# A change to a kernel

A Trainium2 kernel in Tile for eight cores. Each change is traced through the code before it is run; then its result is given, and at the end why.

## The inputs

From the reference program:

~~~python
D_MODEL = 1024
BATCH = 1
SEQ = 1024
DEPTH = 1
ATTN_W = D_MODEL // 2
N_ATTN_HEADS = 8
HEAD_DIM = ATTN_W // N_ATTN_HEADS
POOL_W = D_MODEL - ATTN_W
POOL_WINDOWS = (2, 4, 8, 16)
POOL_C = POOL_W // len(POOL_WINDOWS)
IN_COLS = 3 * ATTN_W + N_ATTN_HEADS + POOL_W
D_FF = 2816
CONV_W = 3
Q_BLOCK = 128
EPS = 1e-6
kernel_name = "hybrid_fox_pool_convffn_adaln"
_drawn_inputs = setup_float32
def setup_float32(seed: int = 0) -> dict:
    key = jax.random.key(0)
    ks = jax.random.split(key, 18)
    f32 = jnp.float32
    nrm = lambda k, shape, s: jax.random.normal(k, shape, f32) * s
    return {
        "x": nrm(ks[0], (BATCH, SEQ, D_MODEL), 1.0),
        "c": nrm(ks[1], (BATCH, D_MODEL), 1.0),
        "mod_w": nrm(ks[2], (DEPTH, D_MODEL, 6 * D_MODEL), 0.5 * D_MODEL ** -0.5),
        "mod_b": nrm(ks[3], (DEPTH, 6 * D_MODEL), 0.02),
        "norm1_g": 1.0 + nrm(ks[4], (DEPTH, D_MODEL), 0.02),
        "norm2_g": 1.0 + nrm(ks[5], (DEPTH, D_MODEL), 0.02),
        "w_in": nrm(ks[6], (DEPTH, D_MODEL, IN_COLS), D_MODEL ** -0.5),
        "b_f": jax.random.uniform(ks[7], (DEPTH, N_ATTN_HEADS), f32, 1.0, 6.0),
        "pool_w": nrm(ks[8], (DEPTH, len(POOL_WINDOWS), POOL_C, POOL_C), POOL_C ** -0.5),
        "pool_scale": 1.0 + nrm(ks[9], (DEPTH, POOL_W), 0.1),
        "w_out": nrm(ks[10], (DEPTH, ATTN_W + POOL_W, D_MODEL), (ATTN_W + POOL_W) ** -0.5),
        "ffn_up": nrm(ks[11], (DEPTH, D_MODEL, 2 * D_FF), D_MODEL ** -0.5),
        "ffn_conv_w": nrm(ks[12], (DEPTH, CONV_W, 2 * D_FF), CONV_W ** -0.5),
        "ffn_conv_b": nrm(ks[13], (DEPTH, 2 * D_FF), 0.02),
        "ffn_down": nrm(ks[14], (DEPTH, D_FF, D_MODEL), D_FF ** -0.5),
        "final_g": 1.0 + nrm(ks[15], (D_MODEL,), 0.02),
    }
def setup_float32(seed=0):
    import zlib
    import numpy as np
    out = dict(_drawn_inputs(seed))
    spreads = {}
    factors = {'norm1_g': 8.0, 'norm2_g': 8.0, 'pool_scale': 3.004, 'ffn_conv_b': 8.0, 'final_g': 2.855}
    for name, (base, spread) in spreads.items():
        noise = np.random.default_rng([zlib.crc32(name.encode()), seed]).standard_normal(out[name].shape)
        drawn = base * np.exp(spread * noise) if base else spread * noise
        out[name] = __import__('jax').numpy.asarray(drawn.astype(out[name].dtype))
    for name, factor in factors.items():
        out[name] = (out[name] * factor).astype(out[name].dtype)
    return out
def setup_inputs():
    return {k: jnp.asarray(v).astype(jnp.bfloat16) for k, v in setup_float32(0).items()}
~~~

## The kernel

This version passes the check below.

~~~python
import numpy as np
import ml_dtypes
from concourse import mybir
import concourse.bass as bass
from concourse.replica_groups import get_cc_xor_peer_info
BF = mybir.dt.bfloat16
F32 = mybir.dt.float32
A = mybir.AluOpType
AF = mybir.ActivationFunctionType
AX = mybir.AxisListType
G8 = [list(range(8))]
ALL = ("core_a", "core_b", "hbm")
NEG = -1.0e30
EPS = 1e-6
FT = ((0, 128), (128, 128), (256, 96))
def input_shard_spec():
    return {
        "w_out": (None, None, "core_a"),
        "ffn_down": (None, None, "core_a"),
        "final_g": ("core_a",),
    }
def _tables():
    k = np.arange(128)
    eye = np.eye(128, dtype=np.float32)
    sb = np.zeros((128, 384), np.float32)
    sb[:, 0:128] = eye
    sb[:, 128:256] = np.where(k[None, :] > k[:, None], NEG, 0.0)
    sb[:, 256:384] = np.where(k[:, None] > k[None, :], NEG, 0.0)
    sf = np.zeros((128, 384), np.float32)
    sf[:, 0:128] = eye
    sf[:, 128:256] = (k[:, None] <= k[None, :])
    sf[:, 256:384] = 1.0
    pb = np.zeros((8, 128, 272), np.float32)
    pf = np.zeros((8, 128, 10), np.float32)
    for r in range(8):
        w = (2, 4, 8, 16)[r // 2]
        d = k[None, :] - k[:, None]
        inside = (d >= 0) & (d < w)
        pb[r, :, 0:128] = inside / float(w) - eye
        pb[r, :, 128:256] = inside / np.minimum(k + 1, w)[None, :] - eye
        d2 = (k[None, :16] + 128) - k[:, None]
        pb[r, :, 256:272] = (d2 < w) / float(w)
        pf[r, :, 0] = 1.0 - r // 4
        pf[r, :, 1] = r // 4
        pf[r, :, 2 + r % 4] = 1.0
        pf[r, :, 6 + r % 4] = 1.0
    return sb.astype(ml_dtypes.bfloat16), sf, pb.astype(ml_dtypes.bfloat16), pf
def kernel(tc, ins, outs):
    nc = tc.nc
    ET = mybir.EngineType
    with tc.manual_schedule(engines={ET.PE, ET.Activation, ET.DVE, ET.SP, ET.Pool}):
        _body(tc, ins, outs)
def _body(tc, ins, outs):
    nc = tc.nc
    out = outs[0][0]
    n_sb, n_sf, n_pb, n_pf = _tables()
    t_sb = nc.inline_tensor(n_sb)
    t_sf = nc.inline_tensor(n_sf)
    t_pb = nc.inline_tensor(n_pb)
    t_pf = nc.inline_tensor(n_pf)
    SYNC = mybir.DependencyInfo(mybir.DependencyClass.Sync, mybir.DependencyReason.DATA)
    def after(later, earlier):
        tc.add_manual_dep(later.ins, earlier.ins.name, SYNC, reason="load order")
    x = ins["x"][0]
    mod_w = ins["mod_w"][0].rearrange("(k p) f -> p k f", p=128)
    w_in = ins["w_in"][0].rearrange("(k p) f -> p k f", p=128)
    w_out = ins["w_out"][0]
    up = ins["ffn_up"][0].rearrange("(k p) f -> p k f", p=128)
    dma = nc.sync.dma_start
    V, S, P, TE = nc.vector, nc.scalar, nc.gpsimd, nc.tensor
    from contextlib import ExitStack
    with ExitStack() as st:
        sb = st.enter_context(tc.sbuf_pool(name="sb", bufs=1))
        wk = st.enter_context(tc.sbuf_pool(name="wk", bufs=2))
        ps = st.enter_context(tc.psum_pool(name="ps", bufs=1))
        def mm_bank(shape=(128, 512), dtype=F32):
            return ps.tile(list(shape), dtype, name="mm", tag="mm", bufs=8)
        def T(name, shape, dtype=BF, tag=None):
            return sb.tile(list(shape), dtype, name=name, tag=tag or name)
        xn = T("xn", [128, 8, 1024], tag="b16a")
        xv = x.rearrange("(t p) f -> p t f", p=128)
        vec = T("vec", [29, 128])
        mbv = T("mbv", [2, 128])
        cst = T("cst", [128, 384])
        S.dma_start(out=vec[0:8, :], in_=ins["c"][:, :].rearrange("a (k p) -> (a k) p", p=128))
        S.dma_start(out=xn[:, 0, :], in_=xv[:, 0, :])
        S.dma_start(out=vec[8:16, :], in_=ins["norm1_g"][0:1, :].rearrange("a (k p) -> (a k) p", p=128))
        S.preload_act_table_set("natural_log_exp_and_others")
        dma(out=cst[:], in_=t_sb[:, :])
        pid = nc.sync.partition_id()
        mw1 = T("mw1", [128, 8, 256], tag="s4")
        for a in range(2):
            dma(out=mw1[:, 4 * a:4 * a + 4, :], in_=mod_w[:, 4 * a:4 * a + 4, bass.ds(pid * 256, 256)])
        mb = ins["mod_b"][0:1, :]
        dma(out=mbv[:], in_=mb[:, bass.ds(pid * 256, 256)].rearrange("a (k p) -> (a k) p", p=128))
        wvf = T("wvf", [128, 8, 65])
        wvs = T("wvs", [128, 8, 65])
        wus = T("wus", [128, 8, 64])
        wqk = T("wqk", [128, 8, 128])
        bf_b = T("bf_b", [128, 1])
        pwt = T("pwt", [128, 64])
        wug = T("wug", [128, 8, 128], tag="s2a")
        cfs = T("cfs", [128, 384], F32)
        dma(out=xn[:, 1, :], in_=xv[:, 1, :])
        dma(out=wvf[:, :, 0:64], in_=w_in[:, :, bass.ds(pid * 64 + 1024, 64)])
        dma(out=wvf[:, :, 64:65], in_=w_in[:, :, bass.ds(pid + 1536, 1)])
        dma(out=xn[:, 2, :], in_=xv[:, 2, :])
        gate0 = dma(out=xn[:, 3, :], in_=xv[:, 3, :])
        dma(out=bf_b[:], in_=ins["b_f"][0:1, bass.ds(pid, 1)].to_broadcast([128, 1]))
        dma(out=wqk[:, :, 0:64], in_=w_in[:, :, bass.ds(pid * 64, 64)])
        dma(out=wqk[:, :, 64:128], in_=w_in[:, :, bass.ds(pid * 64 + 512, 64)])
        dma(out=cfs[:], in_=t_sf[:, :])
        for t in range(4, 6):
            dma(out=xn[:, t, :], in_=xv[:, t, :])
        dma(out=wug[:], in_=w_in[:, :, bass.ds((pid // 2) * 128 + 1544, 128)])
        dma(out=pwt[:], in_=ins["pool_w"][0][bass.ds(pid // 2, 1), :, bass.ds((pid % 2) * 64, 64)].rearrange("a c d -> (a c) d"))
        for t in range(6, 8):
            dma(out=xn[:, t, :], in_=xv[:, t, :])
        dma(out=vec[24:28, :], in_=mb[:, bass.ds(pid * 512 + 2048, 512)].rearrange("a (k p) -> (a k) p", p=128))
        dma(out=vec[16:24, :], in_=ins["norm2_g"][0:1, :].rearrange("a (k p) -> (a k) p", p=128))
        for a in range(2):
            dma(out=vec[28:29, 64 * a:64 * a + 64], in_=ins["pool_scale"][0:1, bass.ds(pid * 64, 64)])
        cpb = T("cpb", [128, 272])
        dma(out=cpb[:], in_=t_pb[bass.ds(pid, 1), :, :].rearrange("a p f -> (a p) f"))
        cpf = T("cpf", [128, 10], F32)
        dma(out=cpf[:], in_=t_pf[bass.ds(pid, 1), :, :].rearrange("a p f -> (a p) f"))
        mw2 = T("mw2", [128, 8, 512], tag="b8")
        for a in range(2):
            dma(out=mw2[:, 4 * a:4 * a + 4, :], in_=mod_w[:, 4 * a:4 * a + 4, bass.ds(pid * 512 + 2048, 512)])
        wc = T("wc", [128, 8, 512])
        for a in range(2):
            dma(out=wc[64 * a:64 * a + 64, :, :], in_=w_out[512 * a:512 * a + 512, :].rearrange("(r p) f -> p r f", p=64))
        xo = T("xo", [128, 2, 512])
        rbp = pid % 4
        chp = pid // 4
        for h in range(2):
            dma(out=xo[:, h, :], in_=x[bass.ds(rbp * 128 + h * 512, 128), bass.ds(chp * 512, 512)])
        cwn = T("cwn", [8, 352])
        for gv in range(2):
            dma(out=cwn[3 * gv:3 * gv + 3, :], in_=ins["ffn_conv_w"][0][:, bass.ds(pid * 352 + gv * 2816, 352)])
            dma(out=cwn[6 + gv:7 + gv, :], in_=ins["ffn_conv_b"][0:1, bass.ds(pid * 352 + gv * 2816, 352)])
        wup = T("wup", [128, 8, 704])
        for a in range(4):
            for gv in range(2):
                dma(out=wup[:, 2 * a:2 * a + 2, gv * 352:(gv + 1) * 352],
                    in_=up[:, 2 * a:2 * a + 2, bass.ds(pid * 352 + gv * 2816, 352)])
        fgb = T("fgb", [128, 512])
        gate1 = dma(out=fgb[:], in_=ins["final_g"][:].unsqueeze(0).to_broadcast([128, 512]))
        wd = T("wd", [128, 3, 8, 512])
        dv = ins["ffn_down"][0].rearrange("(r c) f -> c r f", c=352)
        for i, (o, m) in enumerate(FT):
            for a in range(4):
                dma(out=wd[0:m, i, 2 * a:2 * a + 2, :], in_=dv[o:o + m, 2 * a:2 * a + 2, :])
        ident, maskS, maskT = cst[:, 0:128], cst[:, 128:256], cst[:, 256:384]
        identf, tri, onesf = cfs[:, 0:128], cfs[:, 128:256], cfs[:, 256:384]
        bandm, band0, bandh = cpb[:, 0:128], cpb[:, 128:256], cpb[:, 256:272]
        sel0, sel1, pmask = cpf[:, 0:1], cpf[:, 1:2], cpf[:, 2:10]
        mixg = [T(f"mixg{h}", [128, 8, 128]) for h in range(2)]
        m2g = T("m2g", [128, 8, 4], F32)
        x1g = [[T(f"x1g{h}{e}", [128, 8, 256]) for e in range(2)] for h in range(2)]
        sqg = [T(f"sqg{h}", [128, 8], F32) for h in range(2)]
        fg = [[T(f"fg{h}{i}", [128, 8, 128]) for i in range(3)] for h in range(2)]
        m1g = T("m1g", [128, 8, 2], F32)
        ygt = T("yg", [128, 2, 8, 258], F32, tag="yg")
        yg = [ygt[:, h] for h in range(2)]
        dsts = [ygt, m1g, m2g, *mixg, *x1g[0], *x1g[1], *sqg, *fg[0], *fg[1]]
        block = tc.collective(replica_groups=G8, shared_outs=[d[:] for d in dsts], sems=16)
        zz = T("zz", [128, 512])
        V.memset(zz[:], 0.0)
        cc = block.__enter__()
        s_m1, s_m2, s_mix0, s_mix1, s_x0, s_x1, s_q0, s_q1, s_y0, s_y1, *s_f = cc.sems
        late = {}
        ones_b = T("ones_b", [128, 1])
        V.memset(ones_b[:], 1.0)
        nhalf = T("nhalf", [128, 4], F32)
        P.memset(nhalf[:], -0.5)
        qa = T("qa", [128, 1024])
        ka = T("ka", [128, 1024])
        va = T("va", [128, 8, 130])
        ONE2 = 1.0 + 16256.0 / 8388608.0
        def fills():
            for t in (qa, ka):
                P.memset(t[64:128, :].bitcast(F32), 0.0)
            P.memset(qa[64:67, :].bitcast(F32), ONE2)
            P.memset(ka[96:98, :].bitcast(F32), ONE2)
            P.memset(va[:, :, 64:65], 1.0)
            P.memset(yg[0], 0.0)
        def gather(dst, src, sem, pattern="R p f -> S p R f"):
            inc = cc.remote_dma_broadcast_einops(dst, src, remote_sem=sem, repeat=pattern)
            cc.wait_inc(sem, inc, acquire=[dst])
        def a2a(dst, src, sem):
            inc = cc.remote_dma_broadcast_einops(dst, src, remote_sem=sem, rearrange="R p S f -> S p R f")
            cc.wait_inc(sem, inc, acquire=[dst])
        def mean_eps(dst, ssq):
            V.tensor_scalar(out=dst, in0=ssq, scalar1=1.0 / 1024.0, scalar2=EPS, op0=A.mult, op1=A.add)
        def warm(n):
            for _ in range(n):
                wp = mm_bank()
                TE.matmul(wp[:], zz[:, 0:128], zz[:], start=True, stop=True)
        warm(3)
        ctp = mm_bank([128, 8], BF)
        TE.transpose(ctp[:], vec[0:8, :], ident[0:8, 0:8])
        cs = T("cs", [128, 8], F32)
        V.tensor_copy(out=cs[:], in_=ctp[:])
        ce = T("ce", [128, 8], F32)
        S.activation(out=ce[:], in_=cs[:], func=AF.Exp, scale=-1.0)
        V.tensor_scalar(out=ce[:], in0=ce[:], scalar1=1.0, scalar2=None, op0=A.add)
        V.reciprocal(out=ce[:], in_=ce[:])
        V.tensor_tensor(out=cs[:], in0=cs[:], in1=ce[:], op=A.mult)
        cact = T("cact", [128, 8, 2])
        V.tensor_copy(out=cact[:, :, 0], in_=cs[:])
        V.tensor_tensor(out=cact[:, :, 1], in0=cs[:], in1=cact[:, :, 0], op=A.subtract)
        def matvec(name, w, n, bias):
            p = mm_bank([128, n, 2])
            for i in range(n):
                for k in range(8):
                    TE.matmul(p[:, i, :], w[:, k, i * 128:(i + 1) * 128], cact[:, k, :], start=(k == 0), stop=(k == 7))
            m = T(name, [128, n], F32)
            V.tensor_tensor(out=m[:], in0=p[:, :, 0], in1=bias, op=A.add)
            return m, V.tensor_tensor(out=m[:], in0=m[:], in1=p[:, :, 1], op=A.add)
        vecT = T("vecT", [128, 29], F32)
        xT = T("xT", [128, 8, 1024], tag="b16b")
        ssx = T("ssx", [128, 8], F32)
        rsx = T("rsx", [128, 8], F32)
        rhl = T("rhl", [128, 8, 2])
        rsb = T("rsb", [128, 1024], F32)
        def x_tmm(t):
            tp = mm_bank([128, 1024], BF)
            for k in range(8):
                TE.transpose(tp[:, k * 128:(k + 1) * 128], xn[:, t, k * 128:(k + 1) * 128], ident)
            return tp
        def x_tev(t, tp):
            dst = xT[:, :, t * 128:(t + 1) * 128]
            src = tp[:].rearrange("p (k f) -> p k f", k=8)
            if t % 2:
                V.tensor_copy(out=dst, in_=src)
            else:
                S.copy(out=dst, in_=src)
        def x_transpose(t):
            x_tev(t, x_tmm(t))
        def x_gram(t):
            x_gram_b(t, x_gram_a(t))
        def x_gram_a(t):
            gp = mm_bank([128, 128])
            for k in range(8):
                v = xT[:, k, t * 128:(t + 1) * 128]
                TE.matmul(gp[:], v, v, start=(k == 0), stop=(k == 7))
            return gp
        def x_gram_b(t, gp):
            junk = wk.tile([128, 128], BF, name="junk")
            V.scalar_tensor_tensor(out=junk[:], in0=gp[:], scalar=1.0, in1=ident, op0=A.mult, op1=A.mult, accum_out=ssx[:, t:t + 1])
        def x_rstd(h):
            b = slice(4 * h, 4 * h + 4)
            mean_eps(rsx[:, b], ssx[:, b])
            S.activation(out=rsx[:, b], in_=rsx[:, b], func=AF.Ln)
            S.activation(out=rsx[:, b], in_=rsx[:, b], func=AF.Exp, scale=-0.5)
        def x_rstd_b(h):
            b = slice(4 * h, 4 * h + 4)
            V.tensor_copy(out=rhl[:, b, 0], in_=rsx[:, b])
            V.tensor_tensor(out=rhl[:, b, 1], in0=rsx[:, b], in1=rhl[:, b, 0], op=A.subtract)
        def x_rbc(h):
            rp = mm_bank()
            for j in range(4):
                for c in range(2):
                    TE.matmul(rp[:, j * 128:(j + 1) * 128], rhl[:, 4 * h + j, c:c + 1].to_broadcast([128, 128]), ident, start=(c == 0), stop=(c == 1))
            S.copy(out=rsb[:, h * 512:(h + 1) * 512], in_=rp[:])
        wuT = T("wuT", [128, 8, 128], tag="s2b")
        def pool_weights():
            tp = mm_bank([128, 1024], BF)
            for k in range(8):
                TE.transpose(tp[:, k * 128:(k + 1) * 128], wug[:, k, :], ident)
            S.copy(out=wuT[:].rearrange("p k f -> p (k f)"), in_=tp[:])
        bu1 = T("bu1", [128, 2])
        bu = T("bu", [128, 64], F32)
        def pool_weights_b():
            bp = mm_bank([128, 1])
            for k in range(8):
                TE.matmul(bp[:], wuT_w(k), sh1[:, k:k + 1], start=(k == 0), stop=(k == 7))
            V.tensor_copy(out=bu1[:, 0:1], in_=bp[:])
            V.tensor_tensor(out=bu1[:, 1:2], in0=bp[:], in1=bu1[:, 0:1], op=A.subtract)
            up_ = mm_bank([128, 8, 64])
            for k in range(8):
                TE.matmul(up_[:, k, :], wuT[:, k, :], pwt[:], start=True, stop=True)
            V.tensor_tensor(out=wus[:], in0=up_[:], in1=a1[:].unsqueeze(2).to_broadcast([128, 8, 64]), op=A.mult)
            bq = mm_bank([128, 64])
            for c in range(2):
                TE.matmul(bq[:], bu1[:, c:c + 1].to_broadcast([128, 128]), pwt[:], start=(c == 0), stop=(c == 1))
            V.tensor_copy(out=bu[:], in_=bq[:])
        def wuT_w(k):
            return wug[:, k, :]
        a1 = T("a1", [128, 8], F32)
        sh1 = T("sh1", [128, 8])
        bqk = T("bqk", [128, 1], F32)
        bq8 = T("bq8", [64, 1], F32)
        bvf = T("bvf", [128, 65], F32)
        def scale_qk():
            bqp = mm_bank([128, 1])
            for k in range(8):
                TE.matmul(bqp[:], wqk[:, k, :], sh1[:, k:k + 1], start=(k == 0), stop=(k == 7))
            V.tensor_copy(out=bqk[:], in_=bqp[:])
            V.tensor_scalar(out=bq8[:], in0=bqk[0:64, :], scalar1=0.125, scalar2=None, op0=A.mult)
            for k in range(8):
                if k % 2:
                    S.mul(out=wqk[:, k, :], in_=wqk[:, k, :], mul=a1[:, k:k + 1])
                else:
                    V.tensor_scalar(out=wqk[:, k, :], in0=wqk[:, k, :], scalar1=a1[:, k:k + 1], scalar2=None, op0=A.mult)
        def scale_vf():
            V.tensor_tensor(out=wvs[:], in0=wvf[:], in1=a1[:].unsqueeze(2).to_broadcast([128, 8, 65]), op=A.mult)
            bvp = mm_bank([128, 65])
            for k in range(8):
                TE.matmul(bvp[:], sh1[:, k:k + 1].to_broadcast([128, 128]), wvf[:, k, :], start=(k == 0), stop=(k == 7))
            V.tensor_copy(out=bvf[:], in_=bvp[:])
            V.tensor_tensor(out=bvf[:, 64:65], in0=bvf[:, 64:65], in1=bf_b[:], op=A.add)
        zf = T("zf", [128, 8], F32)
        lf = T("lf", [128, 9], F32)
        pre = T("pre", [128, 8], F32)
        P.memset(lf[:, 0:1], 0.0)
        fs = T("fs", [128, 8, 3])
        def qk_mm(h):
            tok = slice(h * 512, (h + 1) * 512)
            qp = mm_bank()
            for k in range(8):
                TE.matmul(qp[:], wqk[:, k, :], xT[:, k, tok], start=(k == 0), stop=(k == 7))
            return qp
        def qk_evac(h, qp):
            tok = slice(h * 512, (h + 1) * 512)
            qt = wk.tile([128, 512], F32, name="qt", bufs=1)
            V.tensor_tensor(out=qt[:], in0=qp[:], in1=rsb[:, tok], op=A.mult)
            S.activation(out=qa[0:64, tok], in_=qt[0:64, :], func=AF.Identity, bias=bq8[:], scale=0.125)
            V.tensor_scalar(out=ka[0:64, tok], in0=qt[64:128, :], scalar1=bqk[64:128, :], scalar2=None, op0=A.add)
        def project(t, p, w):
            for k in range(8):
                TE.matmul(p[:, t % 4, :], xT[:, k, t * 128:(t + 1) * 128], w[:, k, :], start=(k == 0), stop=(k == 7))
        def scaled(h, p, name, n):
            z = wk.tile([128, 4, n], F32, name=name, tag="act", bufs=3)
            V.tensor_tensor(out=z[:], in0=p[:, :, 0:n], in1=rsx[:, 4 * h:4 * h + 4].unsqueeze(2).to_broadcast([128, 4, n]), op=A.mult)
            return z
        def vf_evac(h, p):
            b = slice(4 * h, 4 * h + 4)
            z = scaled(h, p, "zv", 65)
            V.tensor_tensor(out=zf[:, b], in0=z[:, :, 64], in1=bvf[:, 64:65].to_broadcast([128, 4]), op=A.add)
            P.tensor_tensor(out=va[:, b, 0:64], in0=z[:, :, 0:64], in1=bvf[:, 0:64].unsqueeze(1).to_broadcast([128, 4, 64]), op=A.add)
        def u_mm(h):
            p = mm_bank([128, 4, 64])
            for t in range(4 * h, 4 * h + 4):
                project(t, p, wus)
            return p
        def u_evac(h, p):
            b = slice(4 * h, 4 * h + 4)
            z = scaled(h, p, "zu", 64)
            P.tensor_tensor(out=va[:, b, 65:129], in0=z[:], in1=bu[:].unsqueeze(1).to_broadcast([128, 4, 64]), op=A.add)
        def forget_a(h):
            b = slice(4 * h, 4 * h + 4)
            mn = wk.tile([128, 4], F32, name="mn")
            na = wk.tile([128, 4], F32, name="na")
            S.activation(out=na[:], in_=zf[:, b], func=AF.Abs)
            V.tensor_scalar(out=mn[:], in0=zf[:, b], scalar1=0.0, scalar2=None, op0=A.min)
            S.activation(out=na[:], in_=na[:], func=AF.Exp, scale=-1.0)
            S.activation(out=na[:], in_=na[:], func=AF.Ln, bias=1.0)
            V.tensor_tensor(out=lf[:, 4 * h + 1:4 * h + 5], in0=mn[:], in1=na[:], op=A.subtract)
            n = 4 * h + 4
            V.tensor_tensor_scan(out=pre[:, 0:n], data0=onesf[:, 0:n], data1=lf[:, 0:n], initial=0.0, op0=A.mult, op1=A.add)
        def forget_b(h):
            b = slice(4 * h, 4 * h + 4)
            fp = mm_bank([128, 4])
            TE.matmul(fp[:], tri, lf[:, 4 * h + 1:4 * h + 5], start=True, stop=False)
            TE.matmul(fp[:], onesf, pre[:, b], start=False, stop=True)
            nf = wk.tile([128, 4], F32, name="nf")
            V.tensor_scalar(out=fs[:, b, 0], in0=fp[:], scalar1=-1.0, scalar2=None, op0=A.mult)
            V.scalar_tensor_tensor(out=nf[:], in0=fp[:], scalar=-1.0, in1=fs[:, b, 0], op0=A.mult, op1=A.subtract)
            V.tensor_copy(out=fs[:, b, 1], in_=nf[:])
            V.tensor_tensor(out=fs[:, b, 2], in0=nf[:], in1=fs[:, b, 1], op=A.subtract)
        def forget_c(h):
            tp = mm_bank()
            for j in range(4):
                TE.matmul(tp[64:67, j * 128:(j + 1) * 128], fs[:, 4 * h + j, :], ident, start=True, stop=True)
            S.copy(out=ka[64:67, h * 512:(h + 1) * 512], in_=tp[64:67, :])
        mix = [T(f"mix{h}", [128, 2, 512]) for h in range(2)]
        mneg = T("mneg", [128, 2, 8], F32)
        mhl = T("mhl", [128, 8, 2])
        pTs = [None, None]
        def pool_part(h):
            pp = mm_bank()
            for j in range(4):
                t = 4 * h + j
                TE.matmul(pp[64:128, j * 128:(j + 1) * 128], va[:, t, 65:129], band0 if t == 0 else bandm, start=True, stop=(t == 0))
                if t > 0:
                    TE.matmul(pp[64:128, j * 128:j * 128 + 16], va[:, t - 1, 65:129], bandh, start=False, stop=True)
            S.activation(out=mix[h][64:128, 0, :], in_=pp[64:128, :], func=AF.Identity, bias=0.0, scale=vecT[64:128, 28:29])
            P.tensor_copy(out=mix[h][64:128, 1, :], in_=mix[h][64:128, 0, :])
        def s_rows(i):
            n = (i + 1) * 128
            for c, c0 in enumerate(range(0, n, 512)):
                c1 = min(n, c0 + 512)
                sn = mm_bank()
                TE.matmul(sn[:, 0:c1 - c0], qa[0:67, i * 128:(i + 1) * 128], ka[0:67, c0:c1], start=True, stop=c1 != n)
                if c1 == n:
                    TE.matmul(sn[:, i * 128 - c0:n - c0], ident, maskS, start=False, stop=True)
                V.tensor_reduce(out=mneg[:, c, i:i + 1], in_=sn[:, 0:c1 - c0], axis=AX.X, op=A.max, negate=True)
        def s_max(h):
            hb = slice(4 * h, 4 * h + 4)
            if h:
                V.tensor_tensor(out=mneg[:, 0, hb], in0=mneg[:, 0, hb], in1=mneg[:, 1, hb], op=A.min)
            V.tensor_copy(out=mhl[:, hb, 0], in_=mneg[:, 0, hb])
            V.tensor_tensor(out=mhl[:, hb, 1], in0=mneg[:, 0, hb], in1=mhl[:, hb, 0], op=A.subtract)
        def s_max_t(h):
            tp = mm_bank()
            for j in range(4):
                TE.matmul(tp[96:98, j * 128:(j + 1) * 128], mhl[:, 4 * h + j, :], ident, start=True, stop=True)
            S.copy(out=qa[96:98, h * 512:(h + 1) * 512], in_=tp[96:98, :])
        def s_cols(h, j):
            if pTs[h] is None:
                pTs[h] = T(f"pT{h}", [128, 4 * h + 4, 512], tag=("pT0", "b8")[h])
            lo = max(j - 4 * h, 0) * 128
            sp = mm_bank()
            TE.matmul(sp[:, lo:512], ka[0:98, j * 128:(j + 1) * 128], qa[0:98, h * 512 + lo:(h + 1) * 512], start=True, stop=(j < 4 * h))
            if j >= 4 * h:
                TE.matmul(sp[:, lo:lo + 128], ident, maskT, start=False, stop=True)
            S.activation(out=pTs[h][:, j, lo:512], in_=sp[:, lo:512], func=AF.Exp)
        def attn_out(h):
            pv = mm_bank([128, 4, 65])
            for qi in range(4):
                for j in range(4 * h + qi + 1):
                    TE.matmul(pv[:, qi, :], pTs[h][:, j, qi * 128:(qi + 1) * 128], va[:, j, 0:65], start=(j == 0), stop=(j == 4 * h + qi))
            rc = wk.tile([128, 4, 1], F32, name="rc")
            V.reciprocal(out=rc[:], in_=pv[:, :, 64:65])
            at = wk.tile([128, 4, 64], BF, name="at")
            V.tensor_tensor(out=at[:], in0=pv[:, :, 0:64], in1=rc[:].to_broadcast([128, 4, 64]), op=A.mult)
            return at
        def attn_mix(h, at):
            tps = [mm_bank([64, 512], BF) for _ in range(2)]
            for tp2 in tps:
                for qi in range(4):
                    TE.transpose(tp2[:, qi * 128:(qi + 1) * 128], at[:, qi, :], ident)
            S.copy(out=mix[h][0:64, 1, :], in_=tps[0][:])
            V.tensor_copy(out=mix[h][0:64, 0, :], in_=tps[1][:])
            a2a(mixg[h][:], mix[h][:].rearrange("p c (r f) -> p (c r) f", r=4), (s_mix0, s_mix1)[h])
        m2v = m2g[:].rearrange("p r i -> p (r i)")
        g1 = T("g1", [128, 4], F32)
        g2 = T("g2", [128, 4], F32)
        g2hl = T("g2hl", [128, 4, 2])
        a2o = T("a2o", [128, 4], F32)
        a2 = T("a2", [128, 8], F32)
        sh2 = T("sh2", [128, 8])
        def pick(t, lo, hi):
            V.tensor_scalar(out=t[:], in0=lo, scalar1=sel0, scalar2=None, op0=A.mult)
            V.scalar_tensor_tensor(out=t[:], in0=hi, scalar=sel1, in1=t[:], op0=A.mult, op1=A.add)
        def mod2():
            pick(g1, m2v[:, 0:4], m2v[:, 4:8])
            V.scalar_tensor_tensor(out=a2[:], in0=m2v[:, 16:24], scalar=1.0, in1=vecT[:, 16:24], op0=A.add, op1=A.mult)
            pick(a2o, a2[:, 0:4], a2[:, 4:8])
            pick(g2, m2v[:, 24:28], m2v[:, 28:32])
            V.tensor_copy(out=sh2[:], in_=m2v[:, 8:16])
            V.tensor_copy(out=g2hl[:, :, 0], in_=g2[:])
            V.tensor_tensor(out=g2hl[:, :, 1], in0=g2[:], in1=g2hl[:, :, 0], op=A.subtract)
        def mod2_g2b():
            gp = mm_bank()
            g2b = late["g2b"] = T("g2b", [128, 512], F32, tag="s2a")
            for ct in range(4):
                for c in range(2):
                    TE.matmul(gp[:, ct * 128:(ct + 1) * 128], g2hl[:, ct, c:c + 1].to_broadcast([128, 128]), ident, start=(c == 0), stop=(c == 1))
            S.copy(out=g2b[:], in_=gp[:])
        def x_own():
            xoT = late["xoT"] = T("xoT", [128, 2, 4, 128], tag="s2b")
            for h in range(2):
                tp = mm_bank([128, 4, 128], BF)
                for ct in range(4):
                    TE.transpose(tp[:, ct, :], xo[:, h, ct * 128:(ct + 1) * 128], ident)
                S.copy(out=xoT[:, h, :, :], in_=tp[:])
        x1n = T("x1n", [128, 2, 512], F32, tag="s4")
        x1fs = [None, None]
        def mix_out(h):
            x1f = x1fs[h] = wk.tile([128, 4, 128], F32, name="x1f", bufs=2)
            x1b = wk.tile([128, 4, 128], BF, name="x1b", bufs=2)
            sq = wk.tile([128, 4, 128], BF, name="sq", bufs=2)
            for ct in range(4):
                op = mm_bank([128, 128])
                for r in range(8):
                    TE.matmul(op[:], wc[:, r, ct * 128:(ct + 1) * 128], mixg[h][:, r, :], start=(r == 0), stop=(r == 7))
                V.scalar_tensor_tensor(out=x1f[:, ct, :], in0=op[:], scalar=g1[:, ct:ct + 1], in1=late["xoT"][:, h, ct, :], op0=A.mult, op1=A.add)
                V.tensor_scalar(out=x1b[:, ct, :], in0=x1f[:, ct, :], scalar1=a2o[:, ct:ct + 1], scalar2=None, op0=A.mult)
                S.activation(out=sq[:, ct, :], in_=x1f[:, ct, :], func=AF.Square)
                if ct % 2:
                    e = ct // 2
                    sem = (s_x0, s_x1)[h]
                    inc = cc.remote_dma_broadcast_einops(x1g[h][e][:], x1b[:, 2 * e:2 * e + 2, :].rearrange("p c f -> p (c f)"), remote_sem=sem, repeat="R p f -> S p R f")
            cc.wait_inc(sem, 2 * inc, acquire=[t[:] for t in x1g[h]])
            sqs_[h] = sq
        sqs_ = [None, None]
        def mix_sq(h):
            sq = sqs_[h]
            sqp = mm_bank([128, 1])
            for ct in range(4):
                TE.matmul(sqp[:], sq[:, ct, :], ones_b[:], start=(ct == 0), stop=(ct == 3))
            sqs = wk.tile([128, 1], F32, name="sqs")
            V.tensor_copy(out=sqs[:], in_=sqp[:])
            gather(sqg[h][:].unsqueeze(2), sqs[:], (s_q0, s_q1)[h])
        def x1_nat(h):
            tp = mm_bank()
            for ct in range(4):
                TE.transpose(tp[:, ct * 128:(ct + 1) * 128], x1fs[h][:, ct, :], identf)
            S.copy(out=x1n[:, h, :], in_=tp[:])
        def ktile(h, k):
            return x1g[h][k % 4 // 2][:].rearrange("p (c r) (t f) -> p c t r f", c=2, t=2)[:, k // 4, k % 2]
        rbs = [None, None]
        def norm2_a(h):
            s4 = wk.tile([128, 4], F32, name="s4")
            V.tensor_tensor(out=s4[:], in0=sqg[h][:, 0:4], in1=sqg[h][:, 4:8], op=A.add)
            mean_eps(s4[:], s4[:])
            rb16 = rbs[h] = wk.tile([128, 4], BF, name="rb16")
            if h == 0:
                S.activation(out=s4[:], in_=s4[:], func=AF.Ln)
                S.activation(out=rb16[:], in_=s4[:], func=AF.Exp, scale=-0.5)
            else:
                P.tensor_tensor(out=s4[:], in0=s4[:], in1=nhalf[:], op=A.pow)
                V.tensor_copy(out=rb16[:], in_=s4[:])
        def norm2_b(h):
            rb16 = rbs[h]
            rp = mm_bank()
            for b in range(4):
                TE.matmul(rp[:, b * 128:(b + 1) * 128], rb16[:, b:b + 1].to_broadcast([128, 128]), ident, start=True, stop=True)
            rs = wk.tile([128, 512], BF, name="rs")
            S.copy(out=rs[:], in_=rp[:])
            for k in range(8):
                src = ktile(h, k)
                V.tensor_tensor(out=src, in0=src, in1=rs[:].rearrange("p (r f) -> p r f", r=4), op=A.mult)
        cwf = T("cwf", [128, 3, 8], F32)
        nb = T("nb", [128, 3, 2], F32)
        cbb = T("cbb", [128, 3, 2], F32)
        def ffn_consts():
            cp = mm_bank([128, 3, 8], BF)
            bp = mm_bank([128, 3, 2])
            for i, (o, m) in enumerate(FT):
                TE.transpose(cp[0:m, i, :], cwn[:, o:o + m], ident[0:8, 0:8])
            for i, (o, m) in enumerate(FT):
                for gv in range(2):
                    for k in range(8):
                        TE.matmul(bp[0:m, i, gv:gv + 1], wup[:, k, gv * 352 + o:gv * 352 + o + m], sh2[:, k:k + 1], start=(k == 0), stop=(k == 7))
            return cp, bp
        def ffn_consts_b(cp, bp):
            at_ = late["a"] = T("a", [128, 3, 2, 1026], tag="b16b")
            for sl, m in ((slice(0, 2), 128), (slice(2, 3), 96)):
                n = sl.stop - sl.start
                V.tensor_copy(out=cwf[0:m, sl, :], in_=cp[0:m, sl, :])
                V.tensor_scalar(out=nb[0:m, sl, :], in0=bp[0:m, sl, :], scalar1=-1.0, scalar2=None, op0=A.mult)
                V.tensor_reduce(out=cbb[0:m, sl, :], in_=cwf[0:m, sl, 0:6].rearrange("p i (g j) -> p i g j", g=2), axis=AX.X, op=A.add)
                V.tensor_tensor(out=cbb[0:m, sl, :], in0=cbb[0:m, sl, :], in1=bp[0:m, sl, :], op=A.mult)
                V.tensor_tensor(out=cbb[0:m, sl, :], in0=cbb[0:m, sl, :], in1=cwf[0:m, sl, 6:8], op=A.add)
                V.tensor_copy(out=at_[0:m, sl, :, 0:2], in_=nb[0:m, sl, :].unsqueeze(3).to_broadcast([m, n, 2, 2]))
        cvs = {}
        def up_mm(h, i, gv):
            o, m = FT[i]
            p = mm_bank()
            for k in range(8):
                TE.matmul(p[0:m, :], wup[:, k, gv * 352 + o:gv * 352 + o + m], ktile(h, k), start=(k == 0), stop=(k == 7))
            return p
        def up_conv(h, i, gv, p):
            o, m = FT[i]
            a = late["a"][:, i, gv, :]
            s = 2 + h * 512
            S.copy(out=a[0:m, s:s + 512], in_=p[0:m, :])
            t0 = wk.tile([128, 512], BF, name="t0")
            S.activation(out=t0[0:m, :], in_=p[0:m, :], func=AF.Identity, bias=cbb[0:m, i, gv:gv + 1], scale=cwf[0:m, i, 3 * gv + 2:3 * gv + 3])
            t1 = wk.tile([128, 512], BF, name="t1")
            V.scalar_tensor_tensor(out=t1[0:m, :], in0=a[0:m, s - 1:s + 511], scalar=cwf[0:m, i, 3 * gv + 1:3 * gv + 2], in1=t0[0:m, :], op0=A.mult, op1=A.add)
            t2 = wk.tile([128, 512], BF, name=f"t2{gv}")
            V.scalar_tensor_tensor(out=t2[0:m, :], in0=a[0:m, s - 2:s + 510], scalar=cwf[0:m, i, 3 * gv:3 * gv + 1], in1=t1[0:m, :], op0=A.mult, op1=A.add)
            cvs[gv] = t2
        def up_act(h, i):
            o, m = FT[i]
            th = wk.tile([128, 512], BF, name="th")
            S.activation(out=th[0:m, :], in_=cvs[0][0:m, :], func=AF.Silu)
            at = wk.tile([128, 2, 512], BF, name="act", tag="act", bufs=3)
            V.tensor_tensor(out=at[0:m, 0, :], in0=th[0:m, :], in1=cvs[1][0:m, :], op=A.mult)
            P.tensor_copy(out=at[0:m, 1, :], in_=at[0:m, 0, :])
            a2a(fg[h][i][0:m], at[0:m].rearrange("p c (r f) -> p (c r) f", r=4), s_f[3 * h + i])
        def ffn_up(h, i):
            for gv in range(2):
                up_conv(h, i, gv, up_mm(h, i, gv))
            up_act(h, i)
        def ffn_down(h):
            x2 = wk.tile([128, 512], F32, name="x2", bufs=1)
            yo = wk.tile([128, 258], F32, name="yo", bufs=2)
            for e in range(2):
                c = slice(256 * e, 256 * e + 256)
                p = mm_bank([128, 256])
                n = 0
                for i, (o, m) in enumerate(FT):
                    for r in range(8):
                        TE.matmul(p[:], fg[h][i][0:m, r, :], wd[0:m, i, r, c], start=(n == 0), stop=(n == 23))
                        n += 1
                V.tensor_tensor(out=x2[:, c], in0=p[:], in1=late["g2b"][:, c], op=A.mult)
                V.tensor_tensor(out=x2[:, c], in0=x2[:, c], in1=x1n[:, h, c], op=A.add)
                junk = wk.tile([128, 256], BF, name="junk2")
                S.activation(out=junk[:], in_=x2[:, c], func=AF.Square, accum_out=yo[:, 256 + e:257 + e])
                V.tensor_tensor(out=yo[:, 128 * e:128 * e + 128].bitcast(BF), in0=x2[:, c], in1=fgb[:, c], op=A.mult)
            to_root(h, yo)
        def to_root(h, yo):
            arrivals = {}
            for arm in tc.SwitchCoreId([mybir.EngineType.Pool], n=512):
                rank = arm.logical % 8
                root = arm.logical - rank
                if root not in arrivals:
                    arrivals[root] = sum(get_cc_xor_peer_info(root + r, r, node_id_4=arm.node_id_4).peer_dma_mask.bit_count() for r in range(8))
                to = get_cc_xor_peer_info(arm.logical, rank, node_id_4=arm.node_id_4)
                cc.remote_dma(yg[h][:, rank, :], yo[:], remote_sem=(s_y0, s_y1)[h], pid=to.peer_pid, routing_id=to.peer_routing_id, dma_engine_mask=to.peer_dma_mask)
                if rank == 0:
                    cc.wait_inc((s_y0, s_y1)[h], arrivals[root], acquire=[yg[h]])
        def final(h):
            rs = wk.tile([128, 4], F32, name="rsf")
            r2 = wk.tile([128, 4, 2], F32, name="rsf2")
            V.tensor_tensor(out=r2[:], in0=yg[h][:, 0:4, 256:258], in1=yg[h][:, 4:8, 256:258], op=A.add)
            V.tensor_tensor(out=rs[:], in0=r2[:, :, 0], in1=r2[:, :, 1], op=A.add)
            mean_eps(rs[:], rs[:])
            S.activation(out=rs[:], in_=rs[:], func=AF.Ln)
            S.activation(out=rs[:], in_=rs[:], func=AF.Exp, scale=-0.5)
            for r in (0, 4, 1, 5, 2, 6, 3, 7):
                y = yg[h][:, r, 0:256].bitcast(BF)
                o = late["o"][:, h, r, :]
                if h == 0 and r in (4, 6, 7):
                    P.tensor_scalar(out=o, in0=y, scalar1=rs[:, r % 4:r % 4 + 1], scalar2=None, op0=A.mult)
                elif r in (0, 2, 3) if h == 0 else r in (4, 6, 7):
                    S.mul(out=o, in_=y, mul=rs[:, r % 4:r % 4 + 1])
                else:
                    V.tensor_scalar(out=o, in0=y, scalar1=rs[:, r % 4:r % 4 + 1], scalar2=None, op0=A.mult)
                t = h * 512 + (r % 4) * 128
                dma(out=out[t:t + 128, (r // 4) * 512:(r // 4) * 512 + 512], in_=o)
        btp = mm_bank([128, 2], BF)
        TE.transpose(btp[:], mbv[:], ident[0:2, 0:2])
        mbT = T("mbT", [128, 2], F32)
        after(gate0, V.tensor_copy(out=mbT[:], in_=btp[:]))
        m1, m1w = matvec("m1", mw1, 2, mbT[:])
        gather(m1g[:], m1[:], s_m1)
        fills()
        x_transpose(0)
        V.memset(yg[1], 0.0)
        vtp = mm_bank([128, 16], BF)
        TE.transpose(vtp[:], vec[0:16, :], ident[0:16, 0:16])
        V.tensor_copy(out=vecT[:, 0:16], in_=vtp[:])
        x_transpose(1)
        x_gram(0)
        x_transpose(2)
        x_gram(1)
        m1v = m1g[:].rearrange("p r i -> p (r i)")
        V.scalar_tensor_tensor(out=a1[:], in0=m1v[:, 8:16], scalar=1.0, in1=vecT[:, 8:16], op0=A.add, op1=A.mult)
        V.tensor_copy(out=sh1[:], in_=m1v[:, 0:8])
        scale_vf()
        x_gram(2)
        x_transpose(3)
        vp0 = mm_bank([128, 4, 65])
        project(0, vp0, wvs)
        project(1, vp0, wvs)
        project(2, vp0, wvs)
        x_gram(3)
        x_rstd(0)
        project(3, vp0, wvs)
        x_rstd_b(0)
        vf_evac(0, vp0)
        scale_qk()
        x_rbc(0)
        tp4 = x_tmm(4)
        forget_a(0)
        forget_b(0)
        qp = qk_mm(0)
        forget_c(0)
        qk_evac(0, qp)
        x_tev(4, tp4)
        pool_weights()
        tp5 = x_tmm(5)
        x_tev(5, tp5)
        for i in range(4):
            s_rows(i)
        pool_weights_b()
        tp6 = x_tmm(6)
        s_max(0)
        up0 = u_mm(0)
        x_tev(6, tp6)
        s_max_t(0)
        tp7 = x_tmm(7)
        u_evac(0, up0)
        x_tev(7, tp7)
        gp4 = x_gram_a(4)
        gp5 = x_gram_a(5)
        for j in range(4):
            s_cols(0, j)
        x_gram_b(4, gp4)
        x_gram_b(5, gp5)
        vtp = mm_bank([128, 29], BF)
        TE.transpose(vtp[:], vec[:, :], ident[0:29, 0:29])
        V.tensor_copy(out=vecT[:, 16:29], in_=vtp[:, 16:29])
        pool_part(0)
        x_gram(6)
        x_gram(7)
        x_rstd(1)
        at0 = attn_out(0)
        vp1 = mm_bank([128, 4, 65])
        for t in range(4, 8):
            project(t, vp1, wvs)
        attn_mix(0, at0)
        m2, m2w = matvec("m2", mw2, 4, vecT[:, 24:28])
        gather(m2g[:], m2[:], s_m2)
        x_rstd_b(1)
        vf_evac(1, vp1)
        x_rbc(1)
        forget_a(1)
        qp = qk_mm(1)
        forget_b(1)
        forget_c(1)
        qk_evac(1, qp)
        x_own()
        up1 = u_mm(1)
        u_evac(1, up1)
        mod2()
        mix_out(0)
        for i in range(4, 8):
            s_rows(i)
        cp, bp = ffn_consts()
        s_max(1)
        mix_sq(0)
        s_max_t(1)
        pool_part(1)
        ffn_consts_b(cp, bp)
        mod2_g2b()
        s_cols(1, 0)
        s_cols(1, 1)
        s_cols(1, 2)
        s_cols(1, 3)
        s_cols(1, 4)
        s_cols(1, 5)
        s_cols(1, 6)
        s_cols(1, 7)
        norm2_a(0)
        norm2_b(0)
        at1 = attn_out(1)
        p0 = up_mm(0, 0, 0)
        S.preload_act_table_set("silu_and_others")
        attn_mix(1, at1)
        up_conv(0, 0, 0, p0)
        x1_nat(0)
        p1 = up_mm(0, 0, 1)
        up_conv(0, 0, 1, p1)
        up_act(0, 0)
        mix_out(1)
        p0 = up_mm(0, 1, 0)
        mix_sq(1)
        wd_gate = cc.last_trigger
        up_conv(0, 1, 0, p0)
        p1 = up_mm(0, 1, 1)
        up_conv(0, 1, 1, p1)
        up_act(0, 1)
        p0 = up_mm(0, 2, 0)
        norm2_a(1)
        after(gate1, wd_gate)
        x1_nat(1)
        up_conv(0, 2, 0, p0)
        p1 = up_mm(0, 2, 1)
        norm2_b(1)
        up_conv(0, 2, 1, p1)
        up_act(0, 2)
        ffn_up(1, 0)
        ffn_up(1, 1)
        ffn_up(1, 2)
        S.preload_act_table_set("natural_log_exp_and_others")
        late["o"] = T("o", [128, 2, 8, 512], tag="b16a")
        ffn_down(0)
        final(0)
        ffn_down(1)
        final(1)
        block.__exit__(None, None, None)
~~~

## The check

Each version is built for the chip and then run in the instruction-level simulator with its race detector on. The run must end, and the outputs must be finite and agree with the reference within bounds. A version can fail by a data race, a semaphore race, a deadlock, NaN or inf, wrong values, a read of memory that it has not written, or a refusal by the build. The simulator fills memory that was never written with NaN and refuses most reads of bytes that still belong to an earlier tile. Tile gives a tile its slot at its first write; tiles of one tag take their slots in the order in which the code first writes them, while other ready work may be reordered; a deadlock over slots is found when the kernel is built.

## Change 1, to the kernel above

~~~diff
--- before.py
+++ after.py
@@ -110,9 +110,9 @@
         dma(out=wqk[:, :, 0:64], in_=w_in[:, :, bass.ds(pid * 64, 64)])
         dma(out=wqk[:, :, 64:128], in_=w_in[:, :, bass.ds(pid * 64 + 512, 64)])
         dma(out=cfs[:], in_=t_sf[:, :])
+        dma(out=wug[:], in_=w_in[:, :, bass.ds((pid // 2) * 128 + 1544, 128)])
         for t in range(4, 6):
             dma(out=xn[:, t, :], in_=xv[:, t, :])
-        dma(out=wug[:], in_=w_in[:, :, bass.ds((pid // 2) * 128 + 1544, 128)])
         dma(out=pwt[:], in_=ins["pool_w"][0][bass.ds(pid // 2, 1), :, bass.ds((pid % 2) * 64, 64)].rearrange("a c d -> (a c) d"))
         for t in range(6, 8):
             dma(out=xn[:, t, :], in_=xv[:, t, :])
@@ -185,6 +185,7 @@
             P.memset(ka[96:98, :].bitcast(F32), ONE2)
             P.memset(va[:, :, 64:65], 1.0)
             P.memset(yg[0], 0.0)
+            P.memset(yg[1], 0.0)
         def gather(dst, src, sem, pattern="R p f -> S p R f"):
             inc = cc.remote_dma_broadcast_einops(dst, src, remote_sem=sem, repeat=pattern)
             cc.wait_inc(sem, inc, acquire=[dst])
@@ -216,7 +217,9 @@
                 for k in range(8):
                     TE.matmul(p[:, i, :], w[:, k, i * 128:(i + 1) * 128], cact[:, k, :], start=(k == 0), stop=(k == 7))
             m = T(name, [128, n], F32)
-            V.tensor_tensor(out=m[:], in0=p[:, :, 0], in1=bias, op=A.add)
+            first = V.tensor_tensor(out=m[:], in0=p[:, :, 0], in1=bias, op=A.add)
+            if name == "m1":
+                after(gate0, first)
             return m, V.tensor_tensor(out=m[:], in0=m[:], in1=p[:, :, 1], op=A.add)
         vecT = T("vecT", [128, 29], F32)
         xT = T("xT", [128, 8, 1024], tag="b16b")
@@ -247,7 +250,7 @@
                 TE.matmul(gp[:], v, v, start=(k == 0), stop=(k == 7))
             return gp
         def x_gram_b(t, gp):
-            junk = wk.tile([128, 128], BF, name="junk")
+            junk = wk.tile([128, 128], BF, name="junk", bufs=2)
             V.scalar_tensor_tensor(out=junk[:], in0=gp[:], scalar=1.0, in1=ident, op0=A.mult, op1=A.mult, accum_out=ssx[:, t:t + 1])
         def x_rstd(h):
             b = slice(4 * h, 4 * h + 4)
@@ -282,6 +285,7 @@
             for k in range(8):
                 TE.matmul(up_[:, k, :], wuT[:, k, :], pwt[:], start=True, stop=True)
             V.tensor_tensor(out=wus[:], in0=up_[:], in1=a1[:].unsqueeze(2).to_broadcast([128, 8, 64]), op=A.mult)
+        def pool_bias():
             bq = mm_bank([128, 64])
             for c in range(2):
                 TE.matmul(bq[:], bu1[:, c:c + 1].to_broadcast([128, 128]), pwt[:], start=(c == 0), stop=(c == 1))
@@ -300,10 +304,10 @@
             V.tensor_copy(out=bqk[:], in_=bqp[:])
             V.tensor_scalar(out=bq8[:], in0=bqk[0:64, :], scalar1=0.125, scalar2=None, op0=A.mult)
             for k in range(8):
-                if k % 2:
+                if k in (1, 4):
                     S.mul(out=wqk[:, k, :], in_=wqk[:, k, :], mul=a1[:, k:k + 1])
                 else:
-                    V.tensor_scalar(out=wqk[:, k, :], in0=wqk[:, k, :], scalar1=a1[:, k:k + 1], scalar2=None, op0=A.mult)
+                    (P if k % 2 else V).tensor_scalar(out=wqk[:, k, :], in0=wqk[:, k, :], scalar1=a1[:, k:k + 1], scalar2=None, op0=A.mult)
         def scale_vf():
             V.tensor_tensor(out=wvs[:], in0=wvf[:], in1=a1[:].unsqueeze(2).to_broadcast([128, 8, 65]), op=A.mult)
             bvp = mm_bank([128, 65])
@@ -628,107 +632,107 @@
         btp = mm_bank([128, 2], BF)
         TE.transpose(btp[:], mbv[:], ident[0:2, 0:2])
         mbT = T("mbT", [128, 2], F32)
-        after(gate0, V.tensor_copy(out=mbT[:], in_=btp[:]))
+        V.tensor_copy(out=mbT[:], in_=btp[:])
+        warm(2)
         m1, m1w = matvec("m1", mw1, 2, mbT[:])
         gather(m1g[:], m1[:], s_m1)
         fills()
         x_transpose(0)
-        V.memset(yg[1], 0.0)
         vtp = mm_bank([128, 16], BF)
         TE.transpose(vtp[:], vec[0:16, :], ident[0:16, 0:16])
         V.tensor_copy(out=vecT[:, 0:16], in_=vtp[:])
+        warm(2)
         x_transpose(1)
         x_gram(0)
+        warm(2)
         x_transpose(2)
-        x_gram(1)
+        gp1 = x_gram_a(1)
         m1v = m1g[:].rearrange("p r i -> p (r i)")
         V.scalar_tensor_tensor(out=a1[:], in0=m1v[:, 8:16], scalar=1.0, in1=vecT[:, 8:16], op0=A.add, op1=A.mult)
         V.tensor_copy(out=sh1[:], in_=m1v[:, 0:8])
         scale_vf()
+        x_gram_b(1, gp1)
+        tp3 = x_tmm(3)
         x_gram(2)
-        x_transpose(3)
         vp0 = mm_bank([128, 4, 65])
         project(0, vp0, wvs)
+        x_tev(3, tp3)
         project(1, vp0, wvs)
         project(2, vp0, wvs)
+        scale_qk()
         x_gram(3)
         x_rstd(0)
         project(3, vp0, wvs)
+        pool_weights()
         x_rstd_b(0)
         vf_evac(0, vp0)
-        scale_qk()
         x_rbc(0)
         tp4 = x_tmm(4)
         forget_a(0)
+        warm(1)
         forget_b(0)
+        x_tev(4, tp4)
         qp = qk_mm(0)
         forget_c(0)
         qk_evac(0, qp)
-        x_tev(4, tp4)
-        pool_weights()
+        pool_weights_b()
         tp5 = x_tmm(5)
-        x_tev(5, tp5)
+        tp6 = x_tmm(6)
         for i in range(4):
             s_rows(i)
-        pool_weights_b()
-        tp6 = x_tmm(6)
+            if i == 0:
+                x_tev(6, tp6)
         s_max(0)
         up0 = u_mm(0)
-        x_tev(6, tp6)
         s_max_t(0)
+        x_tev(5, tp5)
+        gp4 = x_gram_a(4)
+        pool_bias()
+        u_evac(0, up0)
         tp7 = x_tmm(7)
-        u_evac(0, up0)
-        x_tev(7, tp7)
-        gp4 = x_gram_a(4)
-        gp5 = x_gram_a(5)
         for j in range(4):
             s_cols(0, j)
         x_gram_b(4, gp4)
-        x_gram_b(5, gp5)
-        vtp = mm_bank([128, 29], BF)
-        TE.transpose(vtp[:], vec[:, :], ident[0:29, 0:29])
+        x_tev(7, tp7)
+        x_gram(5)
+        TE.transpose((vtp := mm_bank([128, 29], BF))[:], vec[:, :], ident[0:29, 0:29])
         V.tensor_copy(out=vecT[:, 16:29], in_=vtp[:, 16:29])
         pool_part(0)
         x_gram(6)
-        x_gram(7)
+        at0 = attn_out(0)
+        gp7 = x_gram_a(7)
+        attn_mix(0, at0)
+        x_gram_b(7, gp7)
         x_rstd(1)
-        at0 = attn_out(0)
         vp1 = mm_bank([128, 4, 65])
         for t in range(4, 8):
             project(t, vp1, wvs)
-        attn_mix(0, at0)
+        x_rstd_b(1)
+        vf_evac(1, vp1)
         m2, m2w = matvec("m2", mw2, 4, vecT[:, 24:28])
         gather(m2g[:], m2[:], s_m2)
-        x_rstd_b(1)
-        vf_evac(1, vp1)
         x_rbc(1)
         forget_a(1)
+        x_own()
+        forget_b(1)
         qp = qk_mm(1)
-        forget_b(1)
         forget_c(1)
         qk_evac(1, qp)
-        x_own()
-        up1 = u_mm(1)
-        u_evac(1, up1)
         mod2()
         mix_out(0)
+        up1 = u_mm(1)
         for i in range(4, 8):
             s_rows(i)
+        u_evac(1, up1)
+        mix_sq(0)
         cp, bp = ffn_consts()
         s_max(1)
-        mix_sq(0)
         s_max_t(1)
         pool_part(1)
         ffn_consts_b(cp, bp)
         mod2_g2b()
-        s_cols(1, 0)
-        s_cols(1, 1)
-        s_cols(1, 2)
-        s_cols(1, 3)
-        s_cols(1, 4)
-        s_cols(1, 5)
-        s_cols(1, 6)
-        s_cols(1, 7)
+        for j in range(8):
+            s_cols(1, j)
         norm2_a(0)
         norm2_b(0)
         at1 = attn_out(1)
~~~

### Trace

1. The hunks, in order.
   - The `wug` load moves ahead of `xn` tiles 4 and 5 on the sync queue (tag `s2a`).
   - `P.memset(yg[1], 0.0)` joins `fills()`; the later `V.memset(yg[1], 0.0)` goes.
   - `gate0` is now tied to `first` inside `matvec`, not to the `mbT` copy.
   - `junk` gets `bufs=2`.
   - The tail of `pool_weights_b` becomes `pool_bias` (`bq`, `bu`).
   - `scale_qk`: ScalarE takes k=1,4, Pool k=3,5,7, VectorE k=0,2,6 of `wqk`.
   - The main sequence is reordered, with `warm` calls added; this changes the lifetimes of `mm` PSUM tiles (8 slots), `vtp`, `up0`, `up1`, `gp1`, `gp4`, `gp7`, `tp3` to `tp7`.

2. `wug` load. It still precedes `pool_weights()`, its first reader. The slot `s2a` goes next to `g2b`, first written in `mod2_g2b()`. The last reads of `wug` are in `pool_weights_b` (`wuT_w(k)`), far earlier. Closed.

3. `gate0` waits for `first`. Does `first` need anything behind `gate0` on the sync queue? Its inputs are `mw1`, `mbv`, `cst` (sync queue, ahead of `gate0`) and `vec[0:8]` (ScalarE queue). On TensorE the order is `warm(3)`, `ctp`, `btp`, `warm(2)`, the m1 matmuls; none reads `xn`. On VectorE, before `first`, stand `cs`, `ce`, `cact` and `mbT`. No cycle. Only the name `m1` adds the edge, so m2 leaves `gate0` alone.

4. `yg[1]` on Pool. The view is fp32 SBUF, [128, 8, 258], which Pool may write. Could a peer's `to_root(1)` write land before this memset? The memset sits in Pool's stream ahead of the `mix` and `fg` sends. A peer reaches `ffn_down(1)` only after reading `fg[1][i]`, which takes a send from this core. `yg[0]` is set on the same engine in the same function and follows the same chain of exchanges. Pool instructions alone give no completion order between cores of that engine, by the Trainium skill's GPSIMD page, but the whole forward path, with waits in both directions, lies between; the tile's acquire in `cc.wait_inc` covers the local side. Closed.

5. `junk` with `bufs=2`: `wk` already has `bufs=2`, so the tag's count is unchanged. No space is added.

6. `pool_weights_b` and `pool_bias`. `bu1` is written by VectorE in the first; `bq` reads it in the second, called later. `u_evac(0, up0)` reads `bu` straight after `pool_bias()`. `wus` is written in `pool_weights_b`, before `u_mm(0)`. `a1` and `sh1` exist since before `scale_vf`. `wuT` is written in `pool_weights()`, which now follows `project(3, ...)`. `xoT` takes tag `s2b` in `x_own()`, after the last `wuT` read. All names have a writer before their read.

7. `scale_qk` on Pool. `P.tensor_scalar` on `wqk[:, 3, :]` reads and writes bf16 SBUF with the fp32 [128, 1] scalar `a1`; no PSUM operand, so Pool's ban on PSUM is kept. The three engines write different k. The `bqp` matmuls read all of unscaled `wqk` first in code, and the tracked write-after-read holds the scalings back. `qk_mm(0)` comes afterwards and reads all eight. Each k is scaled once: 0,2,6; 1,4; 3,5,7. Closed.

8. First half, data order. `x_gram(2)` reads tile 2 of `xT`, written by `x_transpose(2)`. `x_tev(3)` comes before `x_gram(3)`; `x_gram_b(1)`, 2 and 3 all come before `x_rstd(0)`. `vf_evac(0)` follows `x_rstd(0)` and `project(3)`. `x_rbc(0)` follows `x_rstd_b(0)`, and `qk_evac(0)` follows `x_rbc(0)`. `x_gram_a(4)` follows `x_tev(4)`; `x_gram(5)` follows `x_tev(5)`; `x_gram(6)` follows `x_tev(6)`; `x_gram_a(7)` follows `x_tev(7)`. `vecT[:, 16:29]` is written before `pool_part(0)` reads column 28. The walrus binds `vtp` before the copy reads it.

9. PSUM slots around `tp5`. Number the tiles: tp5=0, tp6=1, the four `sn`=2..5, up0=6, the `s_max_t` tile=7, gp4=8. Tile 8 can need slot 0; `x_tev(5, tp5)` stands before `x_gram_a(4)`, and on VectorE it waits only for `s_rows` and `s_max`. Next: bq=9, tp7=10, sp=11..14, gp5=15, vtp=16. Tile 14 would meet up0 (6), evacuated by then; tile 16 would meet gp4 (8), whose `x_gram_b(4)` is ahead in code. No stall, even in strict rotation.

10. PSUM slots around `up1`. `up1 = u_mm(1)` is tile 0. `s_rows(4)` has n=640, so chunks 0:512 and 512:640; i=5, 6 and 7 (n=1024) also give two each. That is 8 `sn` tiles, numbers 1 to 8, and `u_evac(1, up1)` comes only after them. Does tile 8 need `up1`'s slot? With a strict ring it would, and VectorE's evacuation sits behind the reduce of tile 8: a cycle. But slots come from a free pool: `up1` holds one, and the other seven are given back by each `V.tensor_reduce`. Tile 8 can take the slot of tile 1, whose reduce is earlier on VectorE and waits for nothing later. Live need is at most two or so tiles at a time, so this closes on allocation from free slots, with some residual risk.

11. Second half. `x_gram_b(7, gp7)` precedes `x_rstd(1)`; between gp7 and it come two `attn_mix` tiles. `vp1` is evacuated after `x_rstd_b(1)`. `forget_a(1)` precedes `forget_b(1)`, with `x_own` between; `forget_c(1)` follows. `mod2()` follows the m2 gather and `vecT[:, 16:24]`. `mix_out(0)` reads `g1`, `a2o`, `xoT` and `mixg0`, all produced. `u_mm(1)` is the last reader of `xT`; tag `b16b` passes to `a` in `ffn_consts_b`, later. `pool_part(1)` reads `va` tiles 3 to 7 after `u_evac(1)`.

12. Exchanges. The sends run m1, mix0, m2, x0, q0 on every core, as before; each has its own semaphore with unchanged increments. If Pool waits at x0, is `u_evac(1)`, behind it, needed by any core's x0 send? `mix_out(0)` uses only `mixg0`, `wc` and `m2g`, so no. `zu` for h=1 is the fourth `act` tile of three slots; the first, `zv`, was read out long before. No hang.

13. Weighing. No missing write, illegal operand or unordered access was found. The riskiest new access is the eighth `sn` write while `up1` is held; it closes on the seven other slots, each freed by `V.tensor_reduce(out=mneg[:, c, i:i + 1], ...)`. Were slots handed out strictly in rotation, the fault would be a build-time deadlock. The forecast is a pass.

Verdict before the run: it passes the check (chance of passing: 80 in 100).

### Result

The version passed the check.

## Why change 1 passed

A near version read memory that it had not written, or went out of bounds:

~~~text
concourse.bass_interp.WorkerFailure: Worker process crashed during simulation: 1 (exit code 1), 2 (exit code 1), 3 (exit code 1), 4 (exit code 1), 5 (exit code 1), 6 (exit code 1), 7 (exit code 1), 8 (exit code 1)
Worker 1 raised RuntimeError: Attempt to read data for sbuf tensor bu_248 (id: 62) accessed memory that's uninitialized
(The other workers' errors are in this exception's `raised`, and on stderr.)
~~~

From that version to this one:

~~~diff
--- before.py
+++ after.py
@@ -688,6 +688,6 @@
         x_tev(5, tp5)
         gp4 = x_gram_a(4)
+        pool_bias()
         u_evac(0, up0)
-        pool_bias()
         tp7 = x_tmm(7)
         for j in range(4):
~~~

The split of `pool_weights_b` could most easily have broken at `bu`. `bu` was filled inside that function; now its only writer, `V.tensor_copy(out=bu[:], in_=bq[:])`, sits in `pool_bias`, which must be called separately. Its first reader is the Pool add in `u_evac(0, up0)`, which takes `in1=bu[:].unsqueeze(1)`. Tile builds dependencies from the order in which accesses are traced: a write traced after a read cannot supply it.

Here `pool_bias()` stands directly before `u_evac(0, up0)`, so VectorE's write is recorded first and the Pool read waits for it. Its inputs exist too: `bu1` is written in `pool_weights_b()`, called earlier, and `pwt` is loaded.

The near version has the same two calls swapped. There the Pool add precedes any write of `bu`, and the message names that tensor: "sbuf tensor bu_248 ... accessed memory that's uninitialized". The crash follows from the code's order plus the check's rule on unwritten memory.

The other exposed place is `up1`, held across the eight `sn` tiles of `s_rows(4)` to `s_rows(7)`. Each `V.tensor_reduce` frees a slot while `up1` keeps one. This build raised no slot deadlock. The simulator pass says nothing of timing on a chip, which was not run.

The trace in hindsight. The forecast was right. Step 6 decided it: it checked that `bu` has a writer before `u_evac(0, up0)` reads it, which is the order the near version broke.

Step 12 is false in "`mix_out(0)` uses only `mixg0`, `wc` and `m2g`": it also reads `late["xoT"]`, made from `xo` in `x_own()`, and `a2o`, which comes from `a2` and so also from `vecT[:, 16:24]`. None of these depends on `u_evac(1, up1)`, so its conclusion stands.

Step 10 rested partly on a view of slot allocation, free slots rather than a strict ring. The recount holds: eight `sn` tiles after `up1`. The result settles that this order builds without a slot deadlock.

To carry over. When a helper is split and its tail becomes a separate call, check for each tensor the tail writes (here `bu`) that the new call is traced before the first reader.
